# A change to a kernel

A Trainium2 kernel in raw Bass for eight cores. Each change is traced through the code before it is run; then its result is given, and at the end why.

## The inputs

From the reference program:

~~~python
D_MODEL = 1024
BATCH = 16
SEQ = 2048
DEPTH = 1
CHUNK = 64
Q_BLOCK = 128
NORM_EPS = 1e-6
NEG_INF = -1e30
DIFF_HEAD_DIM = 64
DIFF_HEADS = D_MODEL // (2 * DIFF_HEAD_DIM)
DIFF_V_DIM = 2 * DIFF_HEAD_DIM
DIFF_ROT_DIM = DIFF_HEAD_DIM // 4
ROPE_THETA = 500000.0
MLA_HEADS = 8
MLA_NOPE_DIM = 64
MLA_ROPE_DIM = 32
MLA_V_DIM = 64
MLA_Q_LORA = 3 * D_MODEL // 8
MLA_KV_LORA = D_MODEL // 4
MLA_ROPE_THETA = 10000.0
FFN_HIDDEN = ((8 * D_MODEL + 3 * 256 - 1) // (3 * 256)) * 256
PLE_DIM = 256
IN_SPLITS = (
    2 * DIFF_HEADS * DIFF_HEAD_DIM,
    2 * DIFF_HEADS * DIFF_HEAD_DIM,
    DIFF_HEADS * DIFF_V_DIM,
    MLA_Q_LORA,
    MLA_KV_LORA,
    MLA_ROPE_DIM,
    D_MODEL,
    D_MODEL,
)
IN_COLS = sum(IN_SPLITS)
IN_SPLIT_POINTS = [int(c) for c in np.cumsum(IN_SPLITS)[:-1]]
def setup_inputs(seed: int = 0) -> dict:
    key = jax.random.key(seed)
    ks = jax.random.split(key, 32)
    f32 = jnp.float32
    def nrm(k, shape, scale):
        return jax.random.normal(k, shape, f32) * scale
    def gain(k, shape):
        return 1.0 + 0.05 * jax.random.normal(k, shape, f32)
    L, D = DEPTH, D_MODEL
    return {
        "x": nrm(ks[0], (BATCH, SEQ, D), 1.0),
        "p": nrm(ks[1], (DEPTH, BATCH, SEQ, PLE_DIM), 1.0),
        "attn_norm": gain(ks[2], (L, D)),
        "w_in": nrm(ks[3], (L, D, IN_COLS), D ** -0.5),
        "b_gate": nrm(ks[4], (L, 2, D), 0.1),
        "lam_q1": nrm(ks[5], (L, DIFF_HEAD_DIM), 0.1),
        "lam_k1": nrm(ks[6], (L, DIFF_HEAD_DIM), 0.1),
        "lam_q2": nrm(ks[7], (L, DIFF_HEAD_DIM), 0.1),
        "lam_k2": nrm(ks[8], (L, DIFF_HEAD_DIM), 0.1),
        "diff_subln": gain(ks[9], (L, DIFF_V_DIM)),
        "w_o_diff": nrm(ks[10], (L, DIFF_HEADS * DIFF_V_DIM, D), (DIFF_HEADS * DIFF_V_DIM) ** -0.5),
        "q_norm": gain(ks[11], (L, MLA_Q_LORA)),
        "w_uq": nrm(ks[12], (L, MLA_Q_LORA, MLA_HEADS * (MLA_NOPE_DIM + MLA_ROPE_DIM)), MLA_Q_LORA ** -0.5),
        "kv_norm": gain(ks[13], (L, MLA_KV_LORA)),
        "w_ukv": nrm(ks[14], (L, MLA_KV_LORA, MLA_HEADS * (MLA_NOPE_DIM + MLA_V_DIM)), MLA_KV_LORA ** -0.5),
        "w_o_mla": nrm(ks[15], (L, MLA_HEADS * MLA_V_DIM, D), (MLA_HEADS * MLA_V_DIM) ** -0.5),
        "w_out": nrm(ks[16], (L, D, D), D ** -0.5),
        "ffn_norm": gain(ks[17], (L, D)),
        "w_ffn_gate": nrm(ks[18], (L, D, FFN_HIDDEN), D ** -0.5),
        "w_ffn_up": nrm(ks[19], (L, D, FFN_HIDDEN), D ** -0.5),
        "w_ffn_down": nrm(ks[20], (L, FFN_HIDDEN, D), FFN_HIDDEN ** -0.5),
        "ple_norm": gain(ks[21], (L, D)),
        "w_ple_gate": nrm(ks[22], (L, D, D), D ** -0.5),
        "b_ple_gate": nrm(ks[23], (L, D), 0.1),
        "w_ple": nrm(ks[24], (L, PLE_DIM, D), PLE_DIM ** -0.5),
        "final_norm": gain(ks[25], (D,)),
    }
~~~

## The kernel

This version passes the check below. Parts that the changes do not touch are left out, as marked.

~~~python
import math
from contextlib import ExitStack
import numpy as np
import ml_dtypes
import concourse.bass as bass
import concourse.mybir as mybir
from concourse.bass_utils import run_bass_kernel_spmd
F32 = mybir.dt.float32
BF16 = mybir.dt.bfloat16
AF = mybir.ActivationFunctionType
ALU = mybir.AluOpType
AX = mybir.AxisListType
NCORES = 8
SEQ_PER_CORE = 2
SQ = 2048
D = 1024
NT = 16
NB = 4
# ... lines 19 to 29 left out
TRP = 7
# ... lines 31 to 35 left out
        self.filled = [0] * len(SPANS)
        self.at = {}
        self.user = {}
    def begin(self, key, r, counted=True):
        before = sorted({self.user[b] for b in SPANS[r] if b in self.user})
        self.n[r] += 1
        self.filled[r] += counted
        self.at[key] = (r, self.filled[r], self.n[r])
# ... lines 44 to 46 left out
def build_program(nseq=SEQ_PER_CORE):
# ... lines 48 to 82 left out
    with G:
        arena = G.enter_context(nc.sbuf_tensor("arena", [128, 207872 // 2], BF16))
        abase = nc.lookup_mloc(arena).addr
        def at(name, off, shape, dt):
            return nc.alloc_sbuf_tensor_at(name, list(shape), dt, offset=abase + off)
        off = 0
        def const(name, shape, dt):
            nonlocal off
            size = 4 if dt == F32 else 2
            for d in shape[1:]:
                size *= d
            t = at(name, off, shape, dt)
            off += (size + 63) // 64 * 64
            return t
        ident = const("ident_s", [128, 128], BF16)
        ones = const("ones", [128, 128], BF16)
        pdm = const("pdm", [128, 128], BF16)
        pmm = const("pmm", [128, 128], BF16)
        maskl = const("maskl", [128, 128], BF16)
# ... lines 102 to 108 stand in the diff
        stat = const("stat", [128, 64], F32)
        fstat = const("fstat", [128, 64], F32)
        rcs = const("rcs", [128, 16], F32)
        rvt = const("rvt", [128, 16], F32)
        lnv = const("lnv", [128, 16], F32)
        nstat = const("nstat", [128, 64], F32)
        wslot = [const("wslot%d" % i, [128, WS], BF16) for i in range(3)]
        neglam = lsm[:, 5:6]
        R0 = off
        KB = 1024
        x1 = at("x1", R0, [128, NT, D], F32)
        odT = at("odT", R0, [128, 8, SQ], BF16)
        latT = odT
        omT = at("omT", R0 + 32 * KB, [128, 4, SQ], BF16)
        Ct = at("Ct", R0 + 48 * KB, [128, SQ], F32)
        St = at("St", R0 + 56 * KB, [128, SQ], F32)
# ... lines 125 to 135 stand in the diff
            size = 4 if dt == F32 else 2
            for d in shape[1:]:
                size *= d
            t = at(name, z, shape, dt)
            z += (size + 63) // 64 * 64
            return t
        Vbuf = zat("Vbuf", [128, 8704], BF16)
        QT = [zat("QT%d" % i, [128, SQ], BF16) for i in range(2)]
        KT = [zat("KT%d" % i, [128, SQ], BF16) for i in range(2)]
        pt = [zat("pt%d" % i, [128, 1024], BF16) for i in range(6)]
        ubf = [zat("ubf%d" % i, [128, 512], BF16) for i in range(2)]
        rt1 = [zat("rt1%d" % i, [128, 512], F32) for i in range(2)]
# ... lines 148 to 153 left out
        sqs = [[Vbuf[:, (5 * i + j) * 512:(5 * i + j + 1) * 512] for j in range(5)] for i in range(2)]
        lnt = [pt[i][:].bitcast(F32) for i in range(2)]
        rqt = [pt[2 + i][:].bitcast(F32) for i in range(2)]
        Vm = Vbuf[:, 0:16 * 8 * 66].rearrange("p (t h d) -> p t h d", t=16, h=8)
        Vd = Vbuf[:, 0:16 * 4 * 130].rearrange("p (t h d) -> p t h d", t=16, h=4)
        mgT = at("mgT", R0 + 96 * KB, [128, 8, SQ], BF16)
        mc = [[at("mc%d%d" % (k, i), R0 + 128 * KB + 2048 * (4 * i + k), [128, 512], F32) for k in range(4)]
              for i in range(2)]
        xsD = [at("xsD%d" % i, R0 + (64 + 4 * i) * KB, [128, D], F32) for i in range(2)]
        h2T = at("h2T", R0 + 128 * KB, [128, 8, SQ], BF16)
        gbcE = at("gbcE", R0 + 72 * KB, [128, D], F32)
        hnE = [at("hnE%d" % i, R0 + (76 + 2 * i) * KB, [128, D], BF16) for i in range(2)]
        junkE = at("junkE", R0 + 80 * KB, [128, D], BF16)
        hid = at("hid", R0 + 64 * KB, [128, NF, 1024], BF16)
# ... lines 168 to 181 stand in the diff
        junks = {"A": junkA, "E": junkE, "G": junkN}
        NORM = {"A": 0, "E": 1, "G": 2}
        psum = G.enter_context(nc.psum_tensor("ps", [128, 4096], F32))
        ptr_bf = psum[:, 3584:4096].bitcast(BF16)
        accd = psum[:, 2048:3584].rearrange("p (b n) -> p b n", b=3)[:, :, 0:387].rearrange("p b (k d) -> p b k d", k=3)
        def bk(b):
            return psum[:, b * 512:(b + 1) * 512]
# ... lines 189 to 194 left out
        full = [sem("full%d" % i) for i in range(11)]
        back = [sem("back%d" % i) for i in range(11)]
        wfull = [sem("wfull%d" % i) for i in range(3)]
        d_const = sem("d_const")
        d_gbc = sem("d_gbc")
        d_xsA = [sem("d_xsA%d" % i) for i in range(3)]
# ... lines 201 to 203 left out
        d_tab = sem("d_tab")
        d_bbc = sem("d_bbc")
        d_y = [sem("d_y%d" % i) for i in range(2)]
# ... lines 207 to 215 left out
        l_sq = sem("l_sq")
# ... lines 217 to 229 left out
        B = Banks()
# ... lines 231 to 233 left out
        w_last = {}
# ... lines 235 to 286 left out
        GROUPS = (("m", tuple(range(8))), ("d", tuple(range(4))), ("d", tuple(range(4, 8))))
# ... lines 288 to 296 left out
        def order(g):
# ... lines 298 to 300 left out
            rounds, queue, sums, odns, fins = [], [], [], [], []
# ... lines 302 to 312 left out
            while (i + 1) * size < len(st) or av * size < len(st) or queue or sums or odns:
# ... lines 314 to 326 left out
                middle = [("sum", h_, qt) for r, h_, qt in sums if r <= i] + [("odn", h_, qt) for r, h_, qt in odns if r <= i]
                fins += [(i + 1, h_, qt) for r, h_, qt in odns if r <= i]
                odns = [x for x in odns if x[0] > i] + [(i + 1, h_, qt) for r, h_, qt in sums if r <= i]
                sums = [x for x in sums if x[0] > i]
                for k in meets:
                    if st[k][3]:
                        if kind == "m":
                            fins.append((i + 2, st[k][0], st[k][1]))
                        else:
                            sums.append((i + 1, st[k][0], st[k][1]))
                two = [x for _ in range(2 if kind == "m" and len(queue) > 12 else 1) for x in piece(i)]
                rounds.append((first, begun, one, meets, middle, two))
# ... lines 339 to 344 stand in the diff
            def use(key, b, counted=True):
                for r, n in B.begin(key, b, counted):
                    e.wait_ge(back[r], n)
            def wait_w(key):
                slot, count, _ = loads[key]
                e.wait_ge(wfull[slot], count)
            def transposes(key, s, st, t):
                T = (s * 3 + NORM[st]) * NT + t
                use(key, TRP)
                e.wait_ge(n_hn, T + 1)
                src = hns[st][t % 2]
                for c in range(8):
# ... lines 357 to 365 stand in the diff
            def group(out, pairs, done, first=None):
                n = len(pairs)
# ... lines 368 to 376 stand in the diff
                    e.matmul(bk(4)[64:96, :], lhsT=pmm[64:96, 64:96], rhs=ubf[tb % 2][64:96, :], start=True,
                             stop=True).then_inc(full[4], 1)
                    for n, js in enumerate(((0, 1, 2), (3, 4))):
                        e.wait_ge(l_sq, (s * NB + tb) * 5 + js[-1] + 1)
                        use(("ssq", s, tb, n), 5 + n)
                        group(bk(5 + n), [(ones[:], sqs[tb % 2][j]) for j in js], full[5 + n])
                    use(("ssv", s, tb), TRP)
                    for t in range(4):
                        for j in (3, 4):
# ... lines 386 to 405 stand in the diff
                wait_w(("mla", s))
                for t in range(NT):
                    b = 4 + t % 3
                    use(("vm", s, t), b)
                    if t == 0:
                        for j in (3, 4):
                            wait_tile(("lat", s, NB - 1, j))
                    group(bk(b), [(latT[:, 3 + c, t * 128:(t + 1) * 128], wv[:, c, :]) for c in range(2)], full[b])
# ... lines 414 to 430 left out
            def finish(s, kind, h, qt):
# ... lines 432 to 436 left out
                if kind == "m":
                    ro = 64 * (h % 2)
                    wait_tile(("acc", s, "m", h, qt))
                    for i in range(4):
                        ins = e.transpose(out=out[ro:ro + 64, i * 128:(i + 1) * 128], in_=omn[n % 2][:, i, :],
                                          identity=ident[:])
                else:
                    e.wait_ge(f_out, n + 1)
                    for i in range(4):
                        ins = e.transpose(out=out[:, i * 128:(i + 1) * 128], in_=odn[n % 2][:, i, :],
                                          identity=ident[:])
                ins.then_inc(full[b], 1)
            def beside(s, kind, what):
# ... lines 450 to 452 left out
                elif what[0] == "mp":
                    _, h, tb = what
                    cs = slice(tb * 512, (tb + 1) * 512)
                    wuq, wkn, _ = w_mla(s)
# ... lines 457 to 465 left out
                elif what[0] == "mr":
                    _, h, tb = what
# ... lines 468 to 470 left out
                    e.matmul(bk(b)[0:96, :], lhsT=pmm[0:96, 0:96], rhs=ubf[nu % 2][0:96, :], start=True,
                             stop=True).then_inc(full[b], 1)
                    nu += 1
                elif what[0] == "dp":
                    _, h, tb, n, part = what
                    cs = slice(tb * 512, (tb + 1) * 512)
# ... lines 477 to 482 left out
                    for c in range(4 * part, 4 * part + 4):
                        ins = e.matmul(bk(b), lhsT=wx[:, c, :], rhs=hT[:, c, cs], start=c == 0, stop=c == 7)
# ... lines 485 to 487 left out
                else:
                    _, h, tb, n = what
# ... lines 490 to 494 left out
            def pe_attn(s, g):
# ... lines 496 to 501 left out
                def score(k):
                    h, qt, _, _, tiles = st[k]
# ... lines 504 to 508 left out
                    for kt, q0, col in tiles:
                        for m in range(1 if kind == "m" else 2):
# ... lines 511 to 513 left out
                            ins = e.matmul(out, lhsT=KT[sl][rows, kt * 128:(kt + 1) * 128],
                                           rhs=QT[sl][rows, qt * 512 + q0:(qt + 1) * 512], start=True, stop=not diag,
                                           skip_group_check=True)
                            if diag and kind == "m":
                                ins = masked(out, rows, 0)
                        if diag and kind == "d":
                            for m in range(2):
                                ins = masked(pair(r)[:, 512 * m + col:512 * m + 512], slice(64 * m, 64 * m + 64), 0)
                    ins.then_inc(full[r], 1)
                def meet(k):
                    h, qt, first, last, tiles = st[k]
# ... lines 525 to 533 left out
                    for kt, q0, col in tiles:
                        for m in range(1 if kind == "m" else 2):
                            for qi in range(q0 // 128, 4):
# ... lines 537 to 541 left out
                                ins = e.matmul(out, lhsT=p[:, c0:c0 + 128], rhs=vv, start=begin, stop=True,
# ... lines 543 to 555 left out
            def pe_c(s):
                k = 0
                for j in range(8):
                    wga, wgb, wod, wom = w_c(s, j)
                    wait_w(("c", s, j))
                    for tb in range(NB):
                        cs = slice(tb * 512, (tb + 1) * 512)
# ... lines 563 to 588 left out
            def pe_f(s):
                k = 0
                for half in range(2):
                    for fb in range(11):
                        wg, wu = w_gu(s, half, fb)
                        wait_w(("gu", s, half, fb))
                        for fc in range(2):
                            for tbh in range(2):
                                tb = 2 * half + tbh
                                cs = slice(tb * 512, (tb + 1) * 512)
# ... lines 599 to 611 left out
                    for nq in range(4):
                        (wd,) = parts(("dn", s, half, nq), (NF, 256))
                        wait_w(("dn", s, half, nq))
                        for tl in range(8):
                            if nq == 0 and tl % 4 == 0:
                                wait_tile(("gu", s, half, 10, 1, tl // 4, 1))
# ... lines 618 to 627 left out
            def p_transposes(s, q):
# ... lines 629 to 631 left out
                for c in range(2):
                    for t in range(4):
                        ins = e.transpose(out=ptr_bf[:, (4 * c + t) * 128:(4 * c + t + 1) * 128],
                                          in_=pb[:, 4 * q + t, c * 128:(c + 1) * 128], identity=ident[:])
                ins.then_inc(full[TRP], 1)
            def pe_g(s):
# ... lines 638 to 640 left out
                for t in range(NT):
                    ts_ = slice(t * 128, (t + 1) * 128)
                    wait_tile(("nG", s, t))
                    for nh in range(2):
# ... lines 645 to 647 left out
                        group(bk(b), [(ones[:], bhl[:, nh * 512:(nh + 1) * 512])] +
                              [(h2g[t % 2][:, c, :], wpg[:, c, :]) for c in range(8)], full[b])
                        b = RING[(k + 1) % 7]
                        k += 2
                        use(("pl", s, t, nh), b)
                        wait_tile(("pt", s, t // 4))
                        group(bk(b), [(pT[:, c, ts_], wpl[:, c, :]) for c in range(2)], full[b])
                    if t + 2 < NT:
                        transposes(("nG", s, t + 2), s, "G", t + 2)
                for nh in range(2):
                    w_last[("pg", s, nh)] = B.at[("pl", s, NT - 1, nh)][:2]
# ... lines 659 to 666 stand in the diff
                    pe_vd(s, g)
                    pe_attn(s, 1 + g)
                pe_c(s)
                pe_d(s)
                pe_f(s)
                pe_g(s)
        def act_prog(e):
            own = 0
            def filled(key):
                b, n, _ = B.at[key]
                e.wait_ge(full[b], n)
                return b
            def gone(key):
                b, _, n = B.at[key]
                e.wait_ge(back[b], n)
            def norm_out(st, s, t, out):
                b = filled(("n" + st, s, t))
                e.activation(out=out, in_=ptr_bf.rearrange("p (c t) -> p c t", c=8), func=AF.Copy).then_inc(back[b], 1)
            def squares(s, st, t):
                T = (s * 3 + NORM[st]) * NT + t
                if T >= 16:
                    e.wait_ge(n_hn, T - 15)
                if T:
                    e.wait_ge(n_sq, T)
# ... lines 691 to 707 stand in the diff
                        e.wait_ge(l_tab, s * NB + tb - 1)
                    for n, nrm in enumerate((384.0, 256.0)):
                        b = filled(("ssq", s, tb, n))
                        e.activation(out=lnt[n], in_=bk(b)[:, 0:512], func=AF.Ln, scale=1.0 / nrm,
                                     bias=EPS).then_inc(back[b], 1)
                    b = filled(("ssv", s, tb))
                    e.activation(out=lnv[:, 4 * tb:4 * tb + 4], in_=bk(b)[:, 0:4], func=AF.Ln, scale=1.0 / 256.0,
                                 bias=EPS).then_inc(back[b], 1)
                    gone(("ssv", s, tb))
                    e.activation(out=rqt[tb % 2], in_=lnt[0], func=AF.Exp, scale=-0.5).then_inc(l_rms, 1)
                    e.activation(out=rkv[:, tb * 512:(tb + 1) * 512], in_=lnt[1], func=AF.Exp, scale=-0.5).then_inc(l_rms, 1)
# ... lines 719 to 730 stand in the diff
                    b = filled(("vm", s, t))
                    e.activation(out=Vm[:, t, :, 0:64], in_=bk(b).rearrange("p (h d) -> p h d", h=8), func=AF.Copy,
                                 scale=rvt[:, t:t + 1]).then_inc(back[b], 1)
            def act_attn(s, g):
                kind, _ = GROUPS[g]
                for k, (h, qt, _, _, tiles) in enumerate(ST[g], step0(s, g)):
                    r = filled(("sc", k))
# ... lines 738 to 745 left out
                    e.activation(out=p, in_=sc, func=AF.Exp, scale=SC_M if kind == "m" else SC_D).then_inc(back[r], 1)
            def act_vd(s, g):
                for t in range(0, NT, 2):
                    b = filled(("vd", s, g, t))
                    e.activation(out=Vd[:, t, :, 0:128], in_=bk(b).rearrange("p (h d) -> p h d", h=4),
                                 func=AF.Copy).then_inc(back[b], 1)
            def act_c(s):
                for j in range(8):
                    for tb in range(NB):
# ... lines 755 to 757 left out
                        for n in range(2):
                            b = filled(("c", s, j, tb, n))
                            e.activation(out=mc[K % 2][n][:], in_=bk(b), func=AF.Sigmoid,
                                         bias=vecs[:, 8 * n + j:8 * n + j + 1]).then_inc(back[b], 1)
            def act_f(s):
                before = []
                for half in range(2):
                    for fb in range(11):
                        for fc in range(2):
                            for tbh in range(2):
# ... lines 768 to 770 left out
                                e.activation(out=sg[len(before) % 3][:], in_=bk(b), func=AF.Silu).then_inc(back[b], 1)
# ... lines 772 to 774 left out
            def final_squares(s, t):
# ... lines 776 to 782 left out
                e.activation(out=junkY[:], in_=x1[:, t, :], func=AF.Square, accum_out=stat[:, c:c + 1]).then_inc(q_sq, 1)
            def act_g(s):
# ... lines 785 to 790 left out
                for t in range(NT):
                    for nh in range(2):
# ... lines 793 to 796 left out
                        e.activation(out=gt[n % 3][:], in_=bk(b), func=AF.Sigmoid).then_inc(back[b], 1)
                    if t:
                        final_squares(s, t - 1)
                    if t + 3 < NT:
                        gone(("dn", s, (t + 3) // 8, 3, (t + 3) % 8))
                        squares(s, "G", t + 3)
                    if t + 2 < NT:
                        norm_out("G", s, t + 2, h2g[t % 2][:])
                final_squares(s, NT - 1)
            e.wait_ge(c_lam, 1)
# ... lines 807 to 821 stand in the diff
            own = 0
            def filled(key):
                b, n, _ = B.at[key]
                e.wait_ge(full[b], n)
                return b
            def gone(key):
                b, _, n = B.at[key]
                e.wait_ge(back[b], n)
            def chain(ins):
                nonlocal own
                own += 1
                ins.then_inc(vs, 1)
                e.wait_ge(vs, own)
            def normed(s, st, t):
                T = (s * 3 + NORM[st]) * NT + t
                c = 4 * (T % 16)
                e.wait_ge(n_rstd, T + 1)
                if t >= 2:
                    filled(("n" + st, s, t - 2))
                e.scalar_tensor_tensor(out=hns[st][t % 2][:], in0=xsA[t % 3][:] if st == "A" else x1[:, t, :],
                                       scalar=nstat[:, c + 2:c + 3], in1=gbc[st][:], op0=ALU.mult,
                                       op1=ALU.mult).then_inc(n_hn, 1)
            def norm_out(st, s, t, dst):
# ... lines 845 to 858 stand in the diff
                    b = filled(("krp", s, tb))
                    gone(("lat", s, tb, 5))
                    for i in range(2):
                        ins = e.tensor_tensor(out=KT[i][rr, cs], in0=bk(b)[rr, :], in1=rt1[tb % 2][rr, :], op=ALU.add)
                    ins.then_inc(back[b], 1)
                    e.wait_ge(l_rms, (s * NB + tb) * 3 + 1)
# ... lines 865 to 885 stand in the diff
                filled(("ssv", s, NB - 1))
                e.wait_ge(l_rms, (s + 1) * NB * 3)
                e.memset(Vm[:, :, :, 64:65], 1.0).then_inc(v_one, 1)
                for t in range(1, NT, 2):
                    b = filled(("vm", s, t))
                    e.tensor_scalar(out=Vm[:, t, :, 0:64], in0=bk(b).rearrange("p (h d) -> p h d", h=8),
                                    scalar1=rvt[:, t:t + 1], scalar2=None, op0=ALU.mult).then_inc(back[b], 1)
            nu = 0
            def finish(s, kind, h, qt):
                b = filled(("fin", s, kind, h, qt))
                src = bk(b).bitcast(BF16)
                qs = slice(qt * 512, (qt + 1) * 512)
                if kind == "m":
                    ro = 64 * (h % 2)
                    e.tensor_copy(out=omT[ro:ro + 64, h // 2, qs], in_=src[ro:ro + 64, 0:512]).then_inc(back[b], 1)
                else:
                    e.tensor_scalar(out=odT[:, h, qs], in0=src[:, 0:512], scalar1=vecs[:, 21:22], scalar2=None,
                                    op0=ALU.mult).then_inc(back[b], 1)
            def beside(s, kind, what):
# ... lines 905 to 907 left out
                elif what[0] == "mp":
                    _, h, tb = what
                    cs = slice(tb * 512, (tb + 1) * 512)
                    b = filled(("kn", s, h, tb))
                    e.tensor_tensor(out=KT[h % 2][0:64, cs], in0=bk(b)[0:64, :], in1=rkv[0:64, cs],
                                    op=ALU.mult).then_inc(back[b], 1)
                    b = filled(("uq", s, h, tb))
                    e.tensor_tensor(out=ubf[nu % 2][0:96, :], in0=bk(b)[0:96, :], in1=St[0:96, cs], op=ALU.mult)
                    e.tensor_tensor(out=rt1[nu % 2][0:96, :], in0=bk(b)[0:96, :], in1=Ct[0:96, cs],
                                    op=ALU.mult).then_inc(back[b], 1)
                elif what[0] == "mr":
                    _, h, tb = what
                    cs = slice(tb * 512, (tb + 1) * 512)
                    b = filled(("mr", s, h, tb))
                    gone(("uq", s, h, tb))
                    e.tensor_tensor(out=QT[h % 2][0:96, cs], in0=bk(b)[0:96, :], in1=rt1[nu % 2][0:96, :],
                                    op=ALU.add).then_inc(back[b], 1)
                    nu += 1
                elif what[0] == "dp":
                    _, h, tb, n, part = what
                    if part:
                        cs = slice(tb * 512, (tb + 1) * 512)
                        b = filled(("dp", s, h, tb, n))
                        if (h, tb, n) == (0, 0, 0):
                            e.wait_ge(d_tab, (4 * s + 4) * 16)
                        e.tensor_tensor(out=ubf[nu % 2][:], in0=bk(b), in1=St[:, cs], op=ALU.mult)
                        e.tensor_tensor(out=rt1[nu % 2][:], in0=bk(b), in1=Ct[:, cs], op=ALU.mult).then_inc(back[b], 1)
                else:
                    _, h, tb, n = what
                    cs = slice(tb * 512, (tb + 1) * 512)
                    b = filled(("dr", s, h, tb, n))
                    gone(("dp", s, h, tb, n))
                    e.tensor_tensor(out=(KT, QT)[n][h % 2][:, cs], in0=bk(b), in1=rt1[nu % 2][:],
                                    op=ALU.add).then_inc(back[b], 1)
                    nu += 1
            def dve_attn(s, g):
# ... lines 944 to 946 left out
                def block(k):
                    h, qt, _, _, _ = st[k]
                    n = s * 32 + h * 4 + qt
                    e.wait_ge(a_av, k0 + k + 1)
                    if kind == "m":
# ... lines 952 to 956 left out
                        e.tensor_tensor(out=omn[n % 2][:], in0=accm(a)[:, :, 0:64],
                                        in1=rc.unsqueeze(2).broadcast_to([128, 4, 64]),
                                        op=ALU.mult).then_inc(back[a], 1)
# ... lines 960 to 1020 left out
            def dve_d(s):
                for t in range(NT + 1):
# ... lines 1023 to 1029 left out
                    if t:
                        if t == 1:
                            e.wait_ge(d_gbc, 16 * (3 * s + 2))
# ... lines 1033 to 1036 left out
            def dve_f(s):
                k = 0
                for half in range(2):
                    for fb in range(11):
                        for fc in range(2):
                            for tbh in range(2):
                                gone(("gu", s, half, fb, fc, tbh, 0))
                                b = filled(("gu", s, half, fb, fc, tbh, 1))
                                e.tensor_tensor(out=hid[:, 2 * fb + fc, tbh * 512:(tbh + 1) * 512], in0=bk(b),
                                                in1=sg[k % 3][:], op=ALU.mult).then_inc(back[b], 1)
# ... lines 1047 to 1049 left out
                    for nq in range(4):
                        for tl in range(8):
                            t = half * 8 + tl
                            b = filled(("dn", s, half, nq, tl))
                            e.tensor_tensor(out=x1[:, t, nq * 256:(nq + 1) * 256], in0=bk(b)[:, 0:256],
                                            in1=x1[:, t, nq * 256:(nq + 1) * 256], op=ALU.add).then_inc(back[b], 1)
                            if half and nq < 2 and tl % 4 == 3:
                                q = 2 * nq + tl // 4
                                b = filled(("pt", s, q))
                                e.tensor_copy(out=pT[:, :, q * 512:(q + 1) * 512],
                                              in_=ptr_bf.rearrange("p (c t) -> p c t", c=2)).then_inc(back[b], 1)
                            if half and nq == 3 and tl < 3:
                                if tl == 0:
                                    e.wait_ge(d_gbc, 16 * (3 * s + 3))
                                normed(s, "G", tl)
            def result(s, t):
# ... lines 1066 to 1068 left out
                if T >= 2:
                    e.wait_ge(d_y[T % 2], 16 * (T // 2))
                e.scalar_tensor_tensor(out=ys[T % 2][:], in0=x1[:, t, :], scalar=stat[:, c + 2:c + 3], in1=gfb[:],
                                       op0=ALU.mult, op1=ALU.mult).then_inc(q_y, 1)
            def dve_g(s):
                e.wait_ge(d_bbc, 16 * (s + 1))
                for t in range(NT):
                    for nh in range(2):
# ... lines 1077 to 1080 left out
                        e.tensor_tensor(out=gt[n % 3][:], in0=bk(b), in1=gt[n % 3][:], op=ALU.mult).then_inc(back[b], 1)
# ... lines 1082 to 1095 left out
            chain(e.tensor_copy(out=bhi[32:33, :], in_=brow[32:33, :]))
            e.tensor_tensor(out=bhl[32:33, :], in0=brow[32:33, :], in1=bhi[32:33, :], op=ALU.subtract).then_inc(c_dve, 1)
            e.wait_ge(d_const, 160)
            e.tensor_tensor(out=lprod[:, 0, :], in0=lamt[:, 0, :], in1=lamt[:, 1, :], op=ALU.mult)
            chain(e.tensor_tensor(out=lprod[:, 1, :], in0=lamt[:, 2, :], in1=lamt[:, 3, :], op=ALU.mult))
            e.tensor_reduce(out=lsm[:, 0:2], in_=lprod[:], axis=AX.X, op=ALU.add).then_inc(c_lam, 1)
            e.wait_ge(as_, 1)
# ... lines 1103 to 1110 stand in the diff
                    dve_vd(s, g)
                    dve_attn(s, 1 + g)
                dve_c(s)
                dve_d(s)
                dve_f(s)
                dve_g(s)
        def pool_prog(e):
            own = 0
            def block_rstd(s, h):
                nonlocal own
                for n in range(s * 32 + h * 4, s * 32 + h * 4 + 4):
                    c = 4 * (n % 4)
                    e.wait_ge(f_var, n + 1)
                    e.tensor_scalar(out=fstat[:, 16 + c:20 + c], in0=fstat[:, c:c + 4], scalar1=1.0 / 128, scalar2=EPS,
                                    op0=ALU.mult, op1=ALU.add).then_inc(ps, 1)
# ... lines 1126 to 1142 left out
            def load(key, *pairs):
                slot, _, before = loads[key]
                if before is not None:
                    b, n = w_last[before]
                    e.wait_ge(full[b], n)
# ... lines 1148 to 1155 left out
            for s in range(nseq):
                wl, wkr = w_lat(s)
# ... lines 1158 to 1188 left out
                b, n, _ = B.at[("d", s, NT - 1, 1)]
                e.wait_ge(full[b], n)
# ... lines 1191 to 1210 left out
        def sp_prog(e):
            def gone(key):
                b, _, n = B.at[key]
                e.wait_ge(back[b], n)
            def filled(key):
                b, n, _ = B.at[key]
                e.wait_ge(full[b], n)
# ... lines 1218 to 1223 left out
            def x_tile(s, t):
                if t >= 3:
                    e.wait_ge(n_hn, s * 48 + t - 2)
                e.dma_start(out=xsA[t % 3][:], in_=x_d[s, t * 128:(t + 1) * 128, :]).then_inc(d_xsA[t % 3], 16)
            def tables(k):
                for i, tab in enumerate((Ct, St)):
                    e.dma_start(out=tab[:], in_=tab_d[2 * k + i]).then_inc(d_tab, 16)
            for s in range(nseq):
                if s == 0:
# ... lines 1233 to 1239 stand in the diff
                e.dma_start(out=gbcE[:], in_=g_ffn_d.partition_broadcast(128)).then_inc(d_gbc, 16)
                for t in range(NT):
# ... lines 1242 to 1248 stand in the diff
                    filled(("dn", s, 1, 3, 7))
                    e.dma_start(out=gbcA[:], in_=g_attn_d.partition_broadcast(128)).then_inc(d_gbc, 16)
                    for t in range(3):
                        x_tile(s + 1, t)
                for t in range(NT):
                    T = s * NT + t
                    e.wait_ge(q_y, T + 1)
                    e.dma_start(out=y_d[s, t * 128:(t + 1) * 128, :], in_=ys[T % 2][:]).then_inc(d_y[T % 2], 16)
                if s + 1 < nseq:
                    tables(0)
                    for t in range(3, NT):
                        x_tile(s + 1, t)
            for i in range(2):
                e.wait_ge(d_y[i], 16 * 8 * nseq)
        with nc.Block() as block:
            @block.tensor
            def _(e):
                pe_prog(e)
            @block.scalar
            def _(e):
                act_prog(e)
            @block.vector
            def _(e):
                dve_prog(e)
            @block.gpsimd
            def _(e):
                pool_prog(e)
            @block.sync
            def _(e):
# ... lines 1278 to 1319 left out
def kernel(x, p, attn_norm, w_in, b_gate, lam_q1, lam_k1, lam_q2, lam_k2, diff_subln, w_o_diff, q_norm, w_uq,
# ... lines 1321 to 1325 left out
    B = x.shape[0]
    nseq = B // NCORES
    w_ukv_ = f(w_ukv)[0].reshape(256, 8, 2, 64)
    vecs = np.zeros((128, 24), np.float32)
# ... lines 1330 to 1358 left out
~~~

## The check

Each version is built for the chip and then run in the instruction-level simulator with its race detector on. The run must end, and the outputs must be finite and agree with the reference within bounds. A version can fail by a data race, a semaphore race, a deadlock, NaN or inf, wrong values, a read of memory that it has not written, or a refusal by the build. The simulator fills memory that was never written with NaN and refuses most reads of bytes that still belong to an earlier tile.

## Change 1, to the kernel above

~~~diff
--- before.py
+++ after.py
@@ -102,7 +102,6 @@
         maskr = const("maskr", [128, 64], BF16)
         vecs = const("vecs_s", [128, 24], F32)
         lamt = const("lamt", [128, 4, 64], F32)
-        lprod = const("lprod", [128, 2, 64], F32)
         lsm = const("lsm", [128, 8], F32)
         mhalf = const("mhalf", [128, 1], F32)
         bhl = const("bhl", [128, D], BF16)
@@ -125,11 +124,13 @@
         hT = at("hT", R0 + 64 * KB, [128, 8, SQ], BF16)
         Z = R0 + 96 * KB
         brow = at("brow", R0, [128, D], F32)
+        lprod = at("lprod", R0 + 8 * KB, [128, 2, 64], F32)
         bhi = at("bhi", R0 + 4 * KB, [128, D], BF16)
-        xsA = [at("xsA%d" % i, R0 + (96 + 4 * i) * KB, [128, D], F32) for i in range(3)]
-        gbcA = at("gbcA", R0 + 116 * KB, [128, D], F32)
-        hnA = [at("hnA%d" % i, R0 + (120 + 2 * i) * KB, [128, D], BF16) for i in range(2)]
-        junkA = at("junkA", R0 + 126 * KB, [128, D], BF16)
+        xsA = [at("xsA%d" % i, R0 + (106 + 4 * i) * KB, [128, D], F32) for i in range(3)]
+        gbcA = at("gbcA", R0 + 137 * KB, [128, D], F32)
+        hnA = [at("hnA%d" % i, R0 + (157 + 2 * i) * KB, [128, D], BF16) for i in range(2)]
+        junkA = at("junkA", R0 + 118 * KB, [128, D], BF16)
+        assert R0 + 161 * KB <= 207872
         z = Z
         def zat(name, shape, dt):
             nonlocal z
@@ -168,14 +169,14 @@
         sg = [at("sg%d" % i, R0 + (108 + 2 * i) * KB, [128, 512], F32) for i in range(3)]
         pb = at("pb", R0 + 114 * KB, [128, NT, 256], BF16)
         pT = at("pT", R0 + 128 * KB, [128, 2, SQ], BF16)
-        gbcG = at("gbcG", R0 + 136 * KB, [128, D], F32)
-        gfb = at("gfb", R0 + 140 * KB, [128, D], F32)
+        gbcG = at("gbcG", R0 + 118 * KB, [128, D], F32)
+        gfb = at("gfb", R0 + 122 * KB, [128, D], F32)
         hnG = [at("hnG%d" % i, R0 + (144 + 2 * i) * KB, [128, D], BF16) for i in range(2)]
         gt = [at("gt%d" % i, R0 + (148 + 2 * i) * KB, [128, 512], F32) for i in range(3)]
         junkN = at("junkN", R0 + 154 * KB, [128, D], BF16)
-        junkY = at("junkY", R0 + 124 * KB, [128, D], BF16)
+        junkY = at("junkY", R0 + 141 * KB, [128, D], BF16)
         h2g = [at("h2g%d" % i, R0 + (156 + 2 * i) * KB, [128, 8, 128], BF16) for i in range(2)]
-        ys = [at("ys%d" % i, R0 + (108 + 4 * i) * KB, [128, D], F32) for i in range(2)]
+        ys = [at("ys%d" % i, R0 + (96 + 4 * i) * KB, [128, D], F32) for i in range(2)]
         assert R0 + 160 * KB <= 207872
         gbc = {"A": gbcA, "E": gbcE, "G": gbcG}
         hns = {"A": hnA, "E": hnE, "G": hnG}
@@ -339,6 +340,8 @@
                 i += 1
             return rounds, [x[1:] for x in fins]
         ORDER = [order(g) for g in range(3)]
+        LAT = (5, 0, 1, 2, 3, 4)
+        LAT_AT = ((0, 1), (2,), (3, 4), (5,))
         def xs_count(s, t):
             return 16 * (s * (6, 5, 5)[t % 3] + t // 3 + 1)
         def pe_prog(e):
@@ -357,9 +360,6 @@
                     i = e.transpose(out=ptr_bf[:, c * 128:(c + 1) * 128], in_=src[:, c * 128:(c + 1) * 128],
                                     identity=ident[:])
                 i.then_inc(full[TRP], 1)
-            def pe_norm(s, st):
-                for t in range(NT):
-                    transposes(("n" + st, s, t), s, st, t)
             def wait_tile(key):
                 b, _, n = B.at[key]
                 e.wait_ge(back[b], n)
@@ -368,9 +368,8 @@
                 for i, (lh, rh) in enumerate(pairs):
                     ins = e.matmul(out, lhsT=lh, rhs=rh, start=i == 0, stop=i == n - 1)
                 ins.then_inc(done, 1)
-            def pe_latents(s):
+            def pe_norm_latents(s):
                 wl, wkr = w_lat(s)
-                wait_w(("lat", s))
                 def sums(tb):
                     use(("krp", s, tb), 4)
                     wait_tile(("lat", s, tb, 5))
@@ -386,20 +385,29 @@
                             ins = e.matmul(bk(TRP)[:, t:t + 1], lhsT=sqs[tb % 2][j][:, t * 128:(t + 1) * 128],
                                            rhs=ones[:, 0:1], start=j == 3, stop=j == 4, skip_group_check=True)
                     ins.then_inc(full[TRP], 1)
-                for tb in range(NB):
+                def latent(tb, n):
                     cs = slice(tb * 512, (tb + 1) * 512)
-                    for t in range(4 * tb, 4 * tb + 4):
-                        wait_tile(("nA", s, t))
-                    for n, j in enumerate((5, 0, 1, 2, 3, 4)):
-                        b = (6 * tb + n) % 4
-                        use(("lat", s, tb, j), b)
-                        if j < 5:
-                            group(bk(b), [(wl[:, c, j * 128:(j + 1) * 128], hT[:, c, cs]) for c in range(8)], full[b])
-                        else:
-                            group(bk(b)[64:96, :], [(wkr[:, c, :], hT[:, c, cs]) for c in range(8)], full[b])
-                        if n == 1 and tb:
-                            sums(tb - 1)
-                    w_last[("lat", s)] = B.at[("lat", s, tb, 4)][:2]
+                    j = LAT[n]
+                    if n == 0:
+                        if tb == 0:
+                            wait_w(("lat", s))
+                        for t in (4 * tb + 2, 4 * tb + 3):
+                            wait_tile(("nA", s, t))
+                    b = (6 * tb + n) % 4
+                    use(("lat", s, tb, j), b)
+                    if j < 5:
+                        group(bk(b), [(wl[:, c, j * 128:(j + 1) * 128], hT[:, c, cs]) for c in range(8)], full[b])
+                    else:
+                        group(bk(b)[64:96, :], [(wkr[:, c, :], hT[:, c, cs]) for c in range(8)], full[b])
+                    w_last[("lat", s)] = B.at[("lat", s, tb, j)][:2]
+                for t in range(NT + 4):
+                    if t < NT:
+                        transposes(("nA", s, t), s, "A", t)
+                    tb = t // 4 - 1
+                    if tb > 0 and t % 4 == 1:
+                        sums(tb - 1)
+                    for n in LAT_AT[t % 4] if tb >= 0 else ():
+                        latent(tb, n)
                 sums(NB - 1)
             def pe_vm(s):
                 _, _, wv = w_mla(s)
@@ -659,8 +667,7 @@
             e.wait_ge(d_const, 160)
             e.wait_ge(c_dve, 4)
             for s in range(nseq):
-                pe_norm(s, "A")
-                pe_latents(s)
+                pe_norm_latents(s)
                 pe_vm(s)
                 pe_attn(s, 0)
                 for g in range(2):
@@ -691,17 +698,13 @@
                 c = 4 * (T % 16)
                 e.activation(out=junks[st][:], in_=xsA[t % 3][:] if st == "A" else x1[:, t, :], func=AF.Square,
                              accum_out=nstat[:, c:c + 1]).then_inc(n_sq, 1)
-            def act_norm(s, st, dst, lag, last):
-                for t in range(NT + lag):
-                    if t < NT:
-                        if st == "A":
-                            e.wait_ge(d_xsA[t % 3], xs_count(s, t))
-                        else:
-                            gone(("d", s, t, 1))
-                        squares(s, st, t)
-                    if t >= lag and (t - lag) % 2 == 0 and t - lag < last:
-                        norm_out(st, s, t - lag, dst[:, :, (t - lag) * 128:(t - lag + 1) * 128])
-            def act_latents(s):
+            def act_norm_e(s):
+                for t in range(NT):
+                    gone(("d", s, t, 1))
+                    squares(s, "E", t)
+                    if t >= 2 and t % 2 == 0:
+                        norm_out("E", s, t - 2, h2T[:, :, (t - 2) * 128:(t - 1) * 128])
+            def act_norm_latents(s):
                 def norms(tb):
                     n0 = (s * NB + tb) * 3
                     if n0 >= 6:
@@ -719,12 +722,22 @@
                     e.activation(out=rvt[:, 4 * tb:4 * tb + 4], in_=lnv[:, 4 * tb:4 * tb + 4], func=AF.Exp,
                                  scale=-0.5).then_inc(l_rms, 1)
                     e.wait_ge(l_rms, n0 + 3)
-                for tb in range(NB):
-                    for j in range(5):
-                        b = filled(("lat", s, tb, j))
-                        e.activation(out=sqs[tb % 2][j], in_=bk(b), func=AF.Square).then_inc(l_sq, 1)
-                        if j == 0 and tb:
-                            norms(tb - 1)
+                if s:
+                    for i in range(2):
+                        e.wait_ge(d_y[i], 16 * 8 * s)
+                for t in range(NT + 4):
+                    if t < NT:
+                        e.wait_ge(d_xsA[t % 3], xs_count(s, t))
+                        squares(s, "A", t)
+                    if t % 2 and t < NT:
+                        norm_out("A", s, t - 1, hT[:, :, (t - 1) * 128:t * 128])
+                    tb = t // 4 - 1
+                    if tb > 0 and t % 4 == 1:
+                        norms(tb - 1)
+                    for j in [LAT[n] for n in LAT_AT[t % 4] if tb >= 0]:
+                        if j < 5:
+                            b = filled(("lat", s, tb, j))
+                            e.activation(out=sqs[tb % 2][j], in_=bk(b), func=AF.Square).then_inc(l_sq, 1)
                 norms(NB - 1)
             def act_vm(s):
                 for t in range(0, NT, 2):
@@ -807,15 +820,14 @@
             e.activation(out=lsm[:, 2:4], in_=lsm[:, 0:2], func=AF.Exp).then_inc(as_, 1)
             own += 1
             for s in range(nseq):
-                act_norm(s, "A", hT, 1, NT)
-                act_latents(s)
+                act_norm_latents(s)
                 act_vm(s)
                 act_attn(s, 0)
                 for g in range(2):
                     act_vd(s, g)
                     act_attn(s, 1 + g)
                 act_c(s)
-                act_norm(s, "E", h2T, 2, NT - 2)
+                act_norm_e(s)
                 act_f(s)
                 act_g(s)
         def dve_prog(e):
@@ -845,14 +857,7 @@
                 b = filled(("n" + st, s, t))
                 e.tensor_copy(out=dst[:, :, t * 128:(t + 1) * 128],
                               in_=ptr_bf.rearrange("p (c t) -> p c t", c=8)).then_inc(back[b], 1)
-            def dve_norm_a(s):
-                e.wait_ge(d_gbc, 16 * (3 * s + 1))
-                for t in range(NT + 1):
-                    if t < NT:
-                        normed(s, "A", t)
-                    if t and t % 2 == 0:
-                        norm_out("A", s, t - 1, hT)
-            def dve_latents(s):
+            def dve_norm_latents(s):
                 rr = slice(64, 96)
                 def norms(tb):
                     cs = slice(tb * 512, (tb + 1) * 512)
@@ -865,21 +870,29 @@
                     e.tensor_tensor(out=Ct[0:96, cs], in0=Ct[0:96, cs], in1=rqt[tb % 2][0:96, :], op=ALU.mult)
                     e.tensor_tensor(out=St[0:96, cs], in0=St[0:96, cs], in1=rqt[tb % 2][0:96, :],
                                     op=ALU.mult).then_inc(l_tab, 1)
-                for tb in range(NB):
+                e.wait_ge(d_gbc, 16 * (3 * s + 1))
+                for t in range(NT + 4):
+                    if t < NT:
+                        normed(s, "A", t)
+                    if t and t % 2 == 0 and t <= NT:
+                        norm_out("A", s, t - 1, hT)
+                    tb = t // 4 - 1
                     cs = slice(tb * 512, (tb + 1) * 512)
-                    b = filled(("lat", s, tb, 5))
-                    if tb == 0:
-                        e.wait_ge(d_tab, (4 * s + 2) * 16)
-                    e.tensor_tensor(out=ubf[tb % 2][rr, :], in0=bk(b)[rr, :], in1=St[rr, cs], op=ALU.mult)
-                    e.tensor_tensor(out=rt1[tb % 2][rr, :], in0=bk(b)[rr, :], in1=Ct[rr, cs],
-                                    op=ALU.mult).then_inc(back[b], 1)
-                    for j in range(5):
-                        e.wait_ge(l_sq, (s * NB + tb) * 5 + j + 1)
-                        b, _, _ = B.at[("lat", s, tb, j)]
-                        e.tensor_scalar(out=latT[:, j, cs], in0=bk(b), scalar1=vecs[:, 16 + j:17 + j], scalar2=None,
-                                        op0=ALU.mult).then_inc(back[b], 1)
-                        if j == 0 and tb:
-                            norms(tb - 1)
+                    if tb > 0 and t % 4 == 1:
+                        norms(tb - 1)
+                    for j in [LAT[n] for n in LAT_AT[t % 4] if tb >= 0]:
+                        if j == 5:
+                            b = filled(("lat", s, tb, 5))
+                            if tb == 0:
+                                e.wait_ge(d_tab, (4 * s + 2) * 16)
+                            e.tensor_tensor(out=ubf[tb % 2][rr, :], in0=bk(b)[rr, :], in1=St[rr, cs], op=ALU.mult)
+                            e.tensor_tensor(out=rt1[tb % 2][rr, :], in0=bk(b)[rr, :], in1=Ct[rr, cs],
+                                            op=ALU.mult).then_inc(back[b], 1)
+                        else:
+                            e.wait_ge(l_sq, (s * NB + tb) * 5 + j + 1)
+                            b, _, _ = B.at[("lat", s, tb, j)]
+                            e.tensor_scalar(out=latT[:, j, cs], in0=bk(b), scalar1=vecs[:, 16 + j:17 + j], scalar2=None,
+                                            op0=ALU.mult).then_inc(back[b], 1)
                 norms(NB - 1)
                 e.wait_ge(l_tab, (s + 1) * NB)
             def dve_vm(s):
@@ -1103,8 +1116,7 @@
             chain(e.tensor_tensor(out=lsm[:, 4:5], in0=lsm[:, 3:4], in1=lsm[:, 2:3], op=ALU.subtract))
             chain(e.tensor_scalar(out=lsm[:, 5:6], in0=lsm[:, 4:5], scalar1=-LAM_INIT, scalar2=None, op0=ALU.add))
             for s in range(nseq):
-                dve_norm_a(s)
-                dve_latents(s)
+                dve_norm_latents(s)
                 dve_vm(s)
                 dve_attn(s, 0)
                 for g in range(2):
@@ -1233,7 +1245,8 @@
                     e.dma_start(out=gbcA[:], in_=g_attn_d.partition_broadcast(128)).then_inc(d_gbc, 16)
                     for t in range(NT):
                         x_tile(s, t)
-                    tables(0)
+                        if t == 3:
+                            tables(0)
                 gone(("mr", s, 7, 3))
                 tables(1)
                 e.wait_ge(c_mg, 32 * (s + 1))
@@ -1242,7 +1255,7 @@
                     if t >= 2:
                         gone(("d", s, t - 2, 1))
                     e.dma_start(out=xsD[t % 2][:], in_=x_d[s, t * 128:(t + 1) * 128, :]).then_inc(d_xsD[t % 2], 16)
-                filled(("gu", s, 1, 10, 1, 1, 1))
+                filled(("pt", s, 3))
                 e.dma_start(out=gbcG[:], in_=g_ple_d.partition_broadcast(128)).then_inc(d_gbc, 16)
                 e.dma_start(out=gfb[:], in_=g_fin_d.partition_broadcast(128)).then_inc(d_bbc, 16)
                 if s + 1 < nseq:
~~~

### Trace

Step 1. The hunks in order.
- `lprod` leaves the constants for `R0 + 8 * KB`.
- `xsA` moves to 106–118 KB, `junkA` to 118–120, `gbcA` to 137–141, `hnA` to 157–161. A new assert bounds `R0 + 161 * KB`.
- `gbcG` moves to 118–122, `gfb` to 122–126, `junkY` to 141–143, `ys` to 96–104.
- `LAT` and `LAT_AT` are new schedules for latent pieces per trip.
- PE: `pe_norm` and `pe_latents` merge into `pe_norm_latents` (banks 0–3, 4, 5, 6 and TRP = 7; semaphores `full`, `back`, `l_sq`, `n_hn`, `wfull`).
- ACT: `act_norm` is split into `act_norm_e` and `act_norm_latents`, with a new wait on `d_y`.
- DVE: `dve_norm_a` and `dve_latents` merge into `dve_norm_latents`.
- SP: `tables(0)` is issued after x tile 3 when s = 0; `gbcG` and `gfb` are loaded after `filled(("pt", s, 3))`.

Step 2. Is there space? The printed constants before the slots are 5·256 + 128 + 128 + 1024 + 64 + 64 + 2048 = 4736 bytes, then 960 for the statistics, then 3·2·WS. The limit for R0 is 207872 − 164864 = 43008. WS is in a left-out line. At WS = 6144, R0 would be 42560, which fits; with `lprod` kept (1024 bytes rather than 512, since 2·64·4 = 512, so in fact 512) it would be 43072. That the removal just makes room is consistent, but the value of WS is unseen.

Step 3. Does `lprod` at 8–9 KB meet another user? `brow` holds 0–4 KB and `bhi` 4–6 KB. `latT` (0–32 KB) is written by DVE later; DVE first waits `as_`, which ACT raises after waiting `c_lam`, the reduction's own increment. The read of `lprod` is therefore complete. Closed.

Step 4. The A-phase layout. Z starts at 96 KB: `Vbuf` 17408 bytes to 113, `QT` 113–121, `KT` 121–129, `pt` 129–141, `ubf` 141–143, `rt1` 143–147. `sqs` takes 10·1024 bytes, 96–106. So `xsA` sits over `Vbuf`'s tail, `QT0` and the first KB of `QT1`; `junkA` over `QT1`; `gbcA` over `pt[4]`, `pt[5]`. `lnt` and `rqt` are `pt[0..3]`, 129–137. `KT[i][rr]` is written by `norms` in 121–129, clear of them all. What follows `rt1` (among it `rkv`) is left out, so whether it stays below 157 is unseen.

Step 5. Sequence turnover. `x_tile(1, 0..2)` is issued after `filled(("dn", s, 1, 3, 7))`. `hid` (22·2048 bytes, 64–108) has been read by then; `sg` was read before `hid` was written; `pb` was read by the earlier P transposes. `ys` (96–104) meets `sqs` of s = 1, and ACT waits `d_y[i]` at 16·8·s = 128, eight stores each. `junkA` over `gbcG` is covered by the same wait, since all results precede all stores. These close.

Step 6. `gbcG` at 118–122 lies over `pb` (114–122). The wait `filled(("pt", s, 3))` is on the transposes' own increment, and the Trainium skill's TensorE page says matmuls complete in program order, so all four quarters of `pb` are read. `h2T` (128–160) is no longer touched by `gbcG` and `gfb`. Closed.

Step 7. The merged loop, first trips. PE trip 0 to 3 only transpose. Even tile t is drained by ACT on trip t+1 (`if t % 2 and t < NT: norm_out("A", s, t - 1, ...)`); odd tile t is drained by DVE on trip t+1 (`if t and t % 2 == 0 and t <= NT: norm_out("A", s, t - 1, hT)`). Trip 4: `transposes` of tile 4 needs tile 3 drained, which DVE does on its trip 4 before any latent work. Then `latent(0, 0)`, j = 5, bank 0, and `latent(0, 1)`, j = 0, bank 1. It waits tiles 2 and 3, already drained. Trip 5: j = 1, bank 2. Trip 6: j = 2, 3, banks 3 and 0; bank 0 was freed on DVE trip 4. Trip 7: j = 4, bank 1. Trip 8: tb = 1, banks 2 and 3. No cycle through here.

Step 8. Trip 9, the first with `sums`. Here tb = 9 // 4 − 1 = 1 and 9 % 4 = 1, so PE does `transposes(("nA", 0, 9), ...)` and then `sums(0)`. TRP has now been begun ten times, tiles 0 to 9. `sums(0)` fills banks 4, 5 and 6, then runs `use(("ssv", s, tb), TRP)`. Does this need tile 9 drained? `use` issues `e.wait_ge(back[r], n)` for each earlier user of the bank; the return line of `begin` is left out, but the previous user of bank 7 is tile 9, and its printed count is 10. So PE waits for `back[7]` to reach 10.

Step 9. Who supplies the tenth increment? Tile 9 is odd, so DVE, at its trip 10. Tiles 0 to 8 give only nine; tile 8 is drained by ACT on trip 9. Can DVE reach trip 10? On trip 9 it does `normed(s, "A", 9)`; t is odd, so no `norm_out`. Then `if tb > 0 and t % 4 == 1: norms(tb - 1)` runs `norms(0)`. It takes `krp`, which PE has filled, and then stops at `e.wait_ge(l_rms, (s * NB + tb) * 3 + 1)`, that is `l_rms` ≥ 1.

Step 10. Who raises `l_rms` to 1? ACT, in `norms(0)` on its trip 9. The order printed there is: two Ln activations on `ssq`, `b = filled(("ssv", s, tb))`, the Ln into `lnv`, `gone(("ssv", s, tb))`, and only then the Exp into `rqt` with `.then_inc(l_rms, 1)`. No earlier activation increments `l_rms`. So ACT waits for PE's `ssv` matmuls.

Step 11. The circle: PE waits `back[7]` ≥ 10 before `ssv`; that increment is on DVE's trip 10, behind DVE's wait on `l_rms` ≥ 1; that increment is on ACT, behind `filled(("ssv", 0, 0))`, which is PE's. Could another increment of `back[7]` arrive? ACT's next is tile 10, on its trip 11, behind the same `norms(0)`; the `ssv` Ln is behind `ssv` itself. The engines run their own streams in order, so nothing jumps ahead. In the removed code every tile was drained in `dve_norm_a` before any `norms`, so the edge did not exist.

Step 12. The remaining places. The `d_gbc` counts stay 3s+1, 3s+2, 3s+3. `tables(0)` after tile 3 comes before SP's tile 4, and `d_tab` ≥ 32 is met without PE. Neither breaks the circle.

Step 13. Weighing. The layout moves close where printed, with `rkv` against `hnA` left unseen. The wait circle at trip 9 of the first sequence is on every schedule, before any output, and none of its three waits depends on timing. The forecast is a hang with PE at `ssv`, ACT at `filled(ssv)` and DVE at `l_rms`.

Verdict before the run: it deadlocks (chance of passing: 4 in 100).

### Result

The version deadlocked.

~~~text
DeadlockException: Deadlock detected!
simulate(): machine quiescent with 5 timeline(s) still parked — deadlock:
  Core 0: ACT waits for PE, PE waits for ACT.
  Core 0: ACT is stuck at I-26614 (EventSemaphore, just before kernel.py:717): full7 (Sem107) is 10 and must be >= 11. PE I-330 (Matmult, kernel.py:385) would add 1, but comes 8 instructions after I-322, where PE is stuck; 533 more instructions would add to it.
  Core 0: PE is stuck at I-322 (EventSemaphore, just before kernel.py:385): back7 (Sem118) is 9 and must be >= 10. ACT I-26615 (Activation, kernel.py:717) would add 1, but comes 1 instruction after I-26614, where ACT is stuck; 534 more instructions would add to it.
  Core 0: DVE is stuck at I-31423 (EventSemaphore, just before kernel.py:870): l_rms (Sem148) is 0 and must be >= 1. ACT I-26617 (Activation, kernel.py:720) would add 1, but comes 3 instructions after I-26614, where ACT is stuck; 23 more instructions would add to it.
  Core 0: PL is stuck at I-36823 (EventSemaphore, just before kernel.py:1145): n_sq (Sem144) is 10 and must be >= 11. ACT I-26625 (Activation, kernel.py:699) would add 1, but comes 11 instructions after I-26614, where ACT is stuck; 85 more instructions would add to it.
  Core 0: SP is stuck at I-37919 (EventSemaphore, just before kernel.py:1239): n_hn (Sem146) is 10 and must be >= 11. DVE I-31430 (TensorScalarPtr, kernel.py:853) would add 1, but comes 7 instructions after I-31423, where DVE is stuck; 85 more instructions would add to it.
~~~

## Trying a fix

Steps 8 to 11 found this circle. PE holds `ssv` because `back7` is 9, not 10; ACT needs `full7` at 11, which is `ssv`; DVE needs `l_rms` at 1, before draining tile 9. PE must run `sums` before that odd tile's `transposes`.

~~~diff
--- before.py
+++ after.py
@@ -402,9 +402,9 @@
                     w_last[("lat", s)] = B.at[("lat", s, tb, j)][:2]
                 for t in range(NT + 4):
-                    if t < NT:
-                        transposes(("nA", s, t), s, "A", t)
                     tb = t // 4 - 1
                     if tb > 0 and t % 4 == 1:
                         sums(tb - 1)
+                    if t < NT:
+                        transposes(("nA", s, t), s, "A", t)
                     for n in LAT_AT[t % 4] if tb >= 0 else ():
                         latent(tb, n)
~~~

On trips 9 and 13 `ssv` now follows tile 8 or 12, which ACT drains before its `norms`; on trip 17 it follows tile 15, drained by DVE on trip 16. The next transpose waits for ACT's `ssv` read, and `begin` recounts both uses in PE order. The latent banks keep their order. The main risk is a hidden overlap of left-out buffers with `hnA`, or a left-out Pool wait; the printed orders all close. Chance of passing: 87 in 100.

The patched version passed the check.

The run confirms that `sums` ahead of the transposes opens the circle and that no second fault hid behind it on the simulator; it was not run on a chip. The patch cures the fault. It gives up the transposes of tiles 9 and 13 ahead of `ssv`. "PE must run `sums` before" is too strong: DVE could instead drain tile 9 on trip 9, before `norms`. The forecast's risk named left-out lines, as a guess.

## Why change 1 failed

The deciding rule comes from the code: each engine runs its own stream in order, and `use` waits for the bank's previous user. So the drain of that user may not stand behind the result of the next one. In the earlier kernel `act_norm` drained the even tiles and `dve_norm_a` the odd ones, each engine before its first `norms`.

A chip would hang too: the semaphore waits can never be met, which the Trainium skill's debugging page lists as a cause of hangs. Not run there.

The trace in hindsight. Steps 8 to 11 decided it. Two side remarks are false, and neither changes the forecast. Step 11 says that every tile was drained in `dve_norm_a`, but that loop drained only the odd tiles and `act_norm` the even ones. Step 5 says that all results precede all stores, but from the third on a result waits on `d_y` for an earlier store; each result precedes its own store, and the wait for all the stores covers `junkA` all the same. Step 2's WS and step 4's place of `rkv` rest on left-out lines. The patched version leaves the layout untouched, so the simulator accepts it, including `hnA` against `rkv`; a chip run is not shown.

To carry over. When two phases that share a PSUM bank are interleaved, list the bank's users in issue order and check that the engine draining the previous user can reach that drain without first waiting for the next user's result.
